# A change to a kernel

A Trainium2 kernel in Tile. Each change is traced through the code before it is run; then its result is given, and at the end why.

## The inputs

From the reference program:

~~~python
D_MODEL = 2048
BATCH = 1
SEQ = 512
DEPTH = 1
N_MIXERS = 4
N_SWA = (DEPTH + 3) // N_MIXERS
N_RWKV = (DEPTH + 2) // N_MIXERS
N_MLSTM = (DEPTH + 1) // N_MIXERS
N_FOX = DEPTH // N_MIXERS
SWA_HEAD_DIM = 64
SWA_HEADS = D_MODEL // SWA_HEAD_DIM
SWA_KV_HEADS = SWA_HEADS // 8
SWA_GROUP = SWA_HEADS // SWA_KV_HEADS
SWA_WIDTH = SWA_HEADS * SWA_HEAD_DIM
SWA_KV_WIDTH = SWA_KV_HEADS * SWA_HEAD_DIM
SWA_IN = 2 * SWA_WIDTH + 2 * SWA_KV_WIDTH
SWA_WINDOW = 128
SWA_BLOCK = 128
REL_BUCKETS = 32
REL_MAX_DIST = 128
RWKV_HEAD_DIM = 64
RWKV_HEADS = D_MODEL // RWKV_HEAD_DIM
RWKV_DECAY_LORA = 96
RWKV_AAA_LORA = 96
RWKV_N_MIX = 6
MLSTM_HEADS = 8
MLSTM_V_DIM = D_MODEL // MLSTM_HEADS
MLSTM_QK_DIM = MLSTM_V_DIM // 2
MLSTM_QK_WIDTH = MLSTM_HEADS * MLSTM_QK_DIM
MLSTM_V_WIDTH = MLSTM_HEADS * MLSTM_V_DIM
MLSTM_IN = 2 * MLSTM_QK_WIDTH + 3 * MLSTM_V_WIDTH + 2 * MLSTM_HEADS
MLSTM_CHUNK = 128
FOX_HEAD_DIM = 64
FOX_HEADS = D_MODEL // FOX_HEAD_DIM
FOX_BLOCK = 128
def setup_inputs(seed=0):
    out = dict(first_inputs(seed))
    for name, value in second_inputs(seed + 1).items():
        if name != "x":
            out[name + "_2"] = value
    return out
def setup_inputs(seed=0):
    import zlib
    import numpy as np
    out = dict(_drawn_inputs(seed))
    spreads = {}
    factors = {'swa_norm': 4.766,
     'swa_q_gain': 8.0,
     'swa_k_gain': 8.0,
     'swa_sinks': 8.0,
     'attn_norm_w_2': 4.489,
     'diff_subln_w_2': 7.967,
     'mla_q_norm_w_2': 8.0,
     'mla_kv_norm_w_2': 8.0,
     'final_norm_w_2': 2.865}
    for name, (base, spread) in spreads.items():
        noise = np.random.default_rng([zlib.crc32(name.encode()), seed]).standard_normal(out[name].shape)
        drawn = base * np.exp(spread * noise) if base else spread * noise
        out[name] = __import__('jax').numpy.asarray(drawn.astype(out[name].dtype))
    for name, factor in factors.items():
        out[name] = (out[name] * factor).astype(out[name].dtype)
    return out
~~~

## The kernel

This version passes the check below. Parts that the changes do not touch are left out, as marked.

~~~python
from contextlib import ExitStack
import math
import concourse.bass as bass
import concourse.tile as tile
from concourse import mybir
from concourse._compat import with_exitstack
from concourse.masks import make_identity
F32 = mybir.dt.float32
F32R = mybir.dt.float32r
ACTF = mybir.ActivationFunctionType
ALU = mybir.AluOpType
AX = mybir.AxisListType
PSUM = bass.MemoryType.PSUM
DRAM = bass.MemoryType.DRAM
D = 2048
KT = 16
S = 512
NTB = 4
# ... lines 19 to 29 left out
def mixer_kernel(ctx, tc, x, rel_bias, swa_norm, w_in1, q_gain, k_gain, sinks, w_out1,
# ... lines 31 to 68 left out
    def pj():
        return ps_pj.tile([128, 512], F32, tag="pj", name="pj")
# ... lines 71 to 80 left out
    ot1_d = dram.tile([KT, 128, S], F32, name="ot1_d")
    ot2_d = dram.tile([KT, 128, S], F32, name="ot2_d")
# ... lines 83 to 100 left out
    class Weights:
# ... lines 102 to 136 left out
        def high(self, u):
            while self.nu < len(self.units) and self.nu <= u:
                r, o, n = self.units[self.nu]
                while self.nr < len(self.raws) and self.nr <= r + RAWB - 2:
                    self.load(self.nr)
                    self.nr += 1
                h = self.pool.tile([128, 512], F32R, tag="wh", name="wh", bufs=self.wb)
                nc.scalar.activation(out=h[:, :n], in_=self.raw_t[r][:, o:o + n], func=ACTF.Copy)
                self.hl[self.nu] = [h, None]
                self.nu += 1
        def low(self, u):
            while self.nl < len(self.units) and self.nl <= u:
                self.high(self.nl)
                r, o, n = self.units[self.nl]
                h = self.hl[self.nl][0]
                l = self.pool.tile([128, 512], F32R, tag="wl", name="wl", bufs=self.wb)
                nc.vector.tensor_tensor(out=l[:, :n], in0=self.raw_t[r][:, o:o + n], in1=f32(h[:, :n]),
                                        op=ALU.subtract)
                self.hl[self.nl][1] = l
                self.nl += 1
        def get(self, ch, k, kmin=None):
# ... lines 158 to 160 left out
            self.low(u)
            if self.nl < self.nu:
                self.low(min(self.nl, lim))
            else:
                self.high(min(self.nu, lim))
# ... lines 166 to 169 left out
    W = Weights()
    class Flow:
# ... lines 172 to 183 left out
        def run_posts(self):
            while self.posts:
                self.posts.pop(0)()
        def feed(self, pieces):
            self.extra.extend(pieces)
        def run_due(self):
            for d in self.later:
                if d[0] <= 0:
                    self.later.remove(d)
                    self.run_posts()
                    d[1]()
                    return
        def unit(self):
            self.run_posts()
# ... lines 198 to 206 left out
        def plan(self, need, units):
            n = 0
            for nd, fn in self.extra:
                if nd == need:
                    break
                n += 1
            self.rate = n / units
        def pump(self):
            need, fn = self.extra.pop(0)
            assert need is None or need in self.done, need
            self.run_posts()
# ... lines 218 to 222 left out
        def flush_later(self):
            while self.later:
                d = min(self.later, key=lambda d: d[0])
                self.later.remove(d)
                self.run_posts()
                d[1]()
            self.run_posts()
# ... lines 230 to 234 left out
    F = Flow()
    def split(h, l, src, scale=None, src_l=None):
        kw = {} if scale is None else {"scale": scale}
        nc.scalar.activation(out=h, in_=src, func=ACTF.Copy, **kw)
        def low():
            if scale is None:
                nc.vector.tensor_tensor(out=l, in0=src, in1=f32(h), op=ALU.subtract)
            else:
                nc.vector.scalar_tensor_tensor(
                    out=l, in0=src, scalar=scale, in1=f32(h), op0=ALU.mult, op1=ALU.subtract)
        F.post(low)
    def k_order(nk, nb):
# ... lines 247 to 251 left out
        return [(k, b, min(k_ for k_, _ in o[i:])) for i, (k, b) in enumerate(o)]
    def proj_n(ch, nk, lhs, outs, evac):
        for k, b, km in k_order(nk, len(outs)):
            wh, wl = W.get(ch, k, km)
# ... lines 256 to 262 left out
    def proj_t(ch, nk, items, keep=False):
        for k, b, km in k_order(nk, len(items)):
            cols, parts, evac = items[b]
            wh, wl = W.get(ch, k, 0 if keep else km)
# ... lines 267 to 278 left out
    c_kv = W.chunk(w_in1[:, 2048:2560], KT, 1, 512)
    c_q = [W.chunk(w_in1[:, g * 512:(g + 1) * 512], KT, 1, 512) for g in range(4)]
    c_g1 = [W.chunk(w_in1[:, 2560 + c * 512:2560 + (c + 1) * 512], KT, 1, 512) for c in range(4)]
    c_o1 = [W.chunk(w_out1[:, c * 512:(c + 1) * 512], KT, 1, 512) for c in range(4)]
    c_cq = W.chunk(w_in2[:, 4096:4608], KT, 1, 512)
    c_ck = W.chunk(w_in2[:, 4608:4928], KT, 1, 320)
    c_pe = W.chunk(uq3[:, :, 128:192], 4, 1, 512)
    c_m, c_dqk, c_dv = {}, {}, {}
    def reg_m(h):
        q = W.chunk(uq3[:, h, 0:128], 4, 4, 128)
        if h % 2 == 0:
            kv = W.chunk(w_ukv[:, h * 256:(h + 2) * 256], 2, 1, 512)
        else:
            kv = W.chunk(w_ukv[:, h * 256:h * 256 + 128], 2, 2, 128)
        c_m[h] = (q, kv)
    def reg_dqk(h):
        c_dqk[h] = W.chunk(a3[:, 0:2, h * 128:(h + 1) * 128], KT, 2, 256)
    def reg_dv(h):
        c_dv[h] = W.chunk(a3[:, 2, h * 128:(h + 1) * 128], KT, 4, 128)
    reg_dqk(0)
    reg_m(0)
    for h in range(8):
        reg_dv(h)
        if h < 7:
            reg_m(h + 1)
            reg_dqk(h + 1)
    c_g2 = [W.chunk(w_in2[:, o:o + 512], KT, 1, 512) for o in (4928, 5440, 3072, 3584)]
    wo2 = [w_out2[1024:2048], w_out2[0:1024]]
    c_o2 = [[W.chunk(w_[:, c * 512:(c + 1) * 512], 8, 1, 512) for w_ in wo2] for c in range(4)]
    identr = const.tile([128, 128], F32R, name="identr")
    ident = f32(identr)
    mhalf = const.tile([128, 8], F32, name="mhalf")
    ones2 = const.tile([128, 2], F32, name="ones2")
    gcols = const.tile([128, 39], F32, name="gcols")
    nsink = const.tile([128, 32], F32, name="nsink")
    gkq = const.tile([128, 64], F32, name="gkq")
    rb2 = const.tile([128, LK], F32, name="rb2")
    rstd1 = const.tile([128, NTB], F32, name="rstd1")
    rstd2 = const.tile([128, NTB], F32, name="rstd2")
    mrstd = const.tile([128, 1], F32, name="mrstd")
    nlam = const.tile([128, 1], F32, name="nlam")
    G1, G2, GQ, GKV, GSUB = 0, 16, 32, 36, 38
    xa = P("xa", side="left")
    xh1 = xa.tile([128, KT, S], F32R, tag="h", name="xh1")
    xl1 = xa.tile([128, KT, S], F32R, tag="l", name="xl1")
    bvec = rb2[:32, :384]
    xs = P("xs", side="right")
    def load_x(c, parts=1):
        t = xs.tile([128, NTB, 512], F32, tag="x", name="xcol", bufs=3)
        n = 512 // parts
        for i in range(parts):
            o = c * 512 + i * n
            nc.sync.dma_start(out=t[:, :, i * n:(i + 1) * n],
                              in_=x[:, o:o + n].rearrange("(t p) c -> p t c", p=128))
        return t
    grow = xs.tile([39, 128], F32, name="grow")
    def load_g(r, ap):
        n = ap.shape[1] // 128
        nc.sync.dma_start(out=grow[r:r + n, :], in_=ap[0].rearrange("(k p) -> k p", p=128))
    load_g(0, swa_norm)
    xc = [xs.tile([128, NTB, 512], F32, tag="x", name="xcol", bufs=3)]
    for i, (a, b) in enumerate(((0, 128), (128, 256), (256, 512))):
        nc.sync.dma_start(out=xc[0][:, :, a:b], in_=x[:, a:b].rearrange("(t p) c -> p t c", p=128))
        if i % 2 == 0:
            W.load(i // 2)
    W.nr = 2
    warm = xs.tile([128, 1], F32, name="warm")
    nc.gpsimd.memset(warm, 0.0)
    nc.scalar.activation(out=warm, in_=warm, func=ACTF.Exp)
    eye = xs.tile([128, 128], F32, name="eye")
    make_identity(nc, eye)
# ... lines 350 to 360 stand in the diff
    ss1 = xs.tile([128, NTB, 4], F32, name="ss1")
    def squares(xcol, c, ss, pool, t):
        junk = pool.tile([128, 512], F32, tag="junk", name="junk", bufs=1)
        nc.scalar.activation(out=junk, in_=xcol[:, t, :], func=ACTF.Square,
                             accum_out=ss[:, t, c:c + 1])
    def x_to_t(xcol, c, i, xh, xl, off, gbase, alt=False):
        k = 4 * c + i
        tp = ps_sc.tile([128, 4, 128], F32, tag="sc", name="xtp") if alt else tpt()
        for t in range(NTB):
            nc.tensor.transpose(tp[:, t, :], xcol[:, t, i * 128:(i + 1) * 128], ident)
        split(xh[:, k, off:off + S], xl[:, k, off:off + S],
              tp.rearrange("p t c -> p (t c)"), gcols[:, gbase + k:gbase + k + 1])
    def row_bcast(dst, col, n=128):
        o = ps_sc.tile([128, 512], F32, tag="sc", name="rbps")
# ... lines 375 to 381 stand in the diff
            load_g(r, ap)
        srow = xs.tile([128, 32], F32, name="srow")
        nc.sync.dma_start(out=srow, in_=sinks[0].partition_broadcast(128))
        gq_t = xs.tile([128, 64], F32, name="gq_t")
        gk_t = xs.tile([128, 64], F32, name="gk_t")
        nc.sync.dma_start(out=gq_t, in_=q_gain[0].partition_broadcast(128))
        nc.sync.dma_start(out=gk_t, in_=k_gain[0].partition_broadcast(128))
        relt = xs.tile([32, 32], F32, name="relt")
        hot = xs.tile([32, 384], F32, name="hot")
        outm = xs.tile([32, 384], F32, name="outm")
        nc.sync.dma_start(out=relt, in_=rel_bias)
        nc.sync.dma_start(out=hot, in_=c_hot)
        nc.sync.dma_start(out=outm, in_=c_out)
        lrow = xs.tile([128, 256], F32, name="lrow")
        nc.sync.dma_start(out=lrow, in_=dlam[0].rearrange("a b -> (a b)").partition_broadcast(128))
        return srow, gq_t, gk_t, relt, hot, outm, lrow
    def spread(g):
        nc.sync.dma_start(
            out=bass.AP(tensor=bd.tensor, offset=bd.offset + g * 8 * 128 * 385,
                        ap=[[128 * 385, 8], [385, 128], [1, 383]]),
            in_=bvec[8 * g:8 * g + 8, 0:383].unsqueeze(1).to_broadcast([8, 128, 383]))
    def misc_c():
        gps = tpt()
        nc.tensor.transpose(gps[:, 0, :39], grow, ident[:39, :39])
        nc.vector.tensor_copy(out=gcols[:, 16:39], in_=gps[:, 0, 16:39])
    def misc_b(srow, gq_t, gk_t, relt, hot, outm, lrow):
        nc.vector.tensor_scalar(out=nsink, in0=srow, scalar1=-1.0, scalar2=None, op0=ALU.mult)
        nc.vector.scalar_tensor_tensor(out=gkq, in0=gq_t, scalar=-0.125, in1=gk_t,
                                       op0=ALU.mult, op1=ALU.mult)
        bps = ps_sc.tile([128, 512], F32, tag="sc", name="bps")
        nc.tensor.matmul(bps[:32, :384], lhsT=relt, rhs=hot, start=True, stop=True)
        nc.vector.scalar_tensor_tensor(out=bvec, in0=bps[:32, :384], scalar=-1.0, in1=outm,
                                       op0=ALU.mult, op1=ALU.add)
        spread(0)
        ljunk = xs.tile([128, 64], F32, name="ljunk")
        ldot = xs.tile([128, 2], F32, name="ldot")
        for i in range(2):
            nc.vector.tensor_tensor(out=ljunk, in0=lrow[:, i * 128:i * 128 + 64],
                                    in1=lrow[:, i * 128 + 64:i * 128 + 128], op=ALU.mult)
            nc.vector.tensor_reduce(out=ldot[:, i:i + 1], in_=ljunk, axis=AX.X, op=ALU.add)
        nc.scalar.activation(out=ldot, in_=ldot, func=ACTF.Exp)
        nc.vector.tensor_tensor(out=nlam, in0=ldot[:, 1:2], in1=ldot[:, 0:1], op=ALU.subtract)
        nc.vector.tensor_scalar(out=nlam, in0=nlam, scalar1=-LAM0, scalar2=None, op0=ALU.add)
    sq_done = set()
# ... lines 426 to 433 stand in the diff
            mi = misc_a()
        if k == 10:
# ... lines 436 to 449 stand in the diff
            ssr = xs.tile([128, NTB], F32, name="ssr")
            nc.vector.tensor_reduce(out=ssr, in_=ss1, axis=AX.X, op=ALU.add)
            rsqrt_mean(rstd1, ssr, D)
        F.run_posts()
        for b in range(NTB):
            ah = xh1[:, k, b * 128:(b + 1) * 128]
            al = xl1[:, k, b * 128:(b + 1) * 128]
# ... lines 457 to 462 stand in the diff
    phase({ACT})
    p1 = P("p1", side="right")
    kth = p1.tile([128, 4, S], F32R, name="kth")
    ktl = p1.tile([128, 4, S], F32R, name="ktl")
    vt = [p1.tile([128, 4, 2, 64], F32R, name=f"v{t}") for t in range(NTB)]
    def hstat():
        return p1.tile([128, 8], F32, tag="st", name="st", bufs=4)
    def qn_t():
        return p1.tile([128, 512], F32, tag="qn", name="qn", bufs=4)
    def qs_t():
        return p1.tile([128, 8, 2, 64], F32R, tag="qs", name="qs", bufs=4)
    kn_all = p1.tile([128, 4, 256], F32, tag="p", name="kn_all", bufs=2)
    for t in range(NTB):
        ps = kv_ps[t]
        nc.scalar.activation(out=kn_all[:, t, :], in_=ps[:, 0:256], func=ACTF.Copy, scale=rstd1[:, t:t + 1])
        split(vt[t][:, :, 0, :], vt[t][:, :, 1, :], ps[:, 256:512].rearrange("p (g d) -> p g d", g=4),
              rstd1[:, t:t + 1])
    def k_norm(t):
        kn = kn_all[:, t, :]
        kn3 = kn.rearrange("p (g d) -> p g d", g=4)
        sq = qn_t()
        nc.scalar.activation(out=sq[:, :256], in_=kn, func=ACTF.Square)
        st = hstat()
        nc.vector.tensor_reduce(out=st[:, :4], in_=sq[:, :256].rearrange("p (g d) -> p g d", g=4),
                                axis=AX.X, op=ALU.add)
        rsqrt_mean(st[:, :4], st[:, :4], 64)
        nc.vector.tensor_tensor(out=kn3, in0=kn3, in1=gkq.unsqueeze(1).to_broadcast([128, 4, 64]),
                                op=ALU.mult)
        nc.vector.tensor_tensor(out=kn3, in0=kn3,
                                in1=st[:, :4].unsqueeze(2).to_broadcast([128, 4, 64]), op=ALU.mult)
        kd = qs_t()
        ks = kd.rearrange("p (e g) d c -> p e g d c", e=2)
        for d in range(2):
            nc.scalar.activation(out=ks[:, 0, :, d, :], in_=kn3, func=ACTF.Copy)
        for d in range(2):
            nc.vector.tensor_tensor(out=ks[:, 1, :, d, :], in0=kn3, in1=f32(ks[:, 0, :, d, :]),
                                    op=ALU.subtract)
        def tr(e, dst):
            tp = tpt()
            for g in range(4):
                nc.tensor.transpose(tp[:, g, :].bitcast(F32R),
                                    ks[:, e, g].rearrange("p a b -> p (a b)"), identr)
            if e == 0:
                nc.scalar.activation(out=dst[:, :, t * 128:(t + 1) * 128], in_=tp, func=ACTF.Copy)
            else:
                nc.vector.tensor_copy(out=dst[:, :, t * 128:(t + 1) * 128], in_=tp)
        F.defer(6, lambda: tr(0, kth))
        F.defer(7, lambda: tr(1, ktl))
        if t + 1 < NTB:
            F.defer(8, lambda: k_norm(t + 1))
    F.defer(4, lambda: k_norm(0))
    qts = {}
    biases = {}
    def swa_bias(g):
        for i in range(2):
            b = p1.tile([128, 4, 256], F32, tag="bias", name="bias", bufs=4)
            h0 = 8 * g + 4 * i
            nc.sync.dma_start(
                out=b,
                in_=bass.AP(tensor=bd.tensor, offset=bd.offset + h0 * 128 * 385 + 127,
                            ap=[[384, 128], [128 * 385, 4], [1, 256]]))
            biases[g, i] = b
    def swa_q(g):
        ps = [pj() for _ in range(NTB)]
        def evac(t):
# ... lines 528 to 559 left out
        proj_n(c_q[g], KT, lambda k, b: (xh1[:, k, b * 128:(b + 1) * 128],
                                         xl1[:, k, b * 128:(b + 1) * 128]), ps, evac)
    def swa_pieces():
# ... lines 563 to 611 left out
        def s2(n, kb):
# ... lines 613 to 617 left out
            for b in range(4):
                nc.tensor.transpose(tp[:, b, :], st[n]["p"][:, b, kb * 128:(kb + 1) * 128], ident)
# ... lines 620 to 631 left out
            tmp = p1.tile([64, 4, 128], F32, tag="otmp", name="otmp", bufs=1)
            nc.scalar.activation(out=tmp.rearrange("p a b -> p (a b)"), in_=o[64:128, :], func=ACTF.Copy)
            ot = p1.tile([128, 2, 128], F32, tag="ot", name="ot", bufs=2)
            o4 = o.rearrange("p (k a c) -> p k a c", k=2, a=2)
            t4 = tmp.rearrange("p (k a) c -> p k a c", a=2)
            def fin():
                for a in range(2):
                    nc.vector.tensor_tensor(out=ot[64 * a:64 * a + 64], in0=o4[0:64, :, a, :],
                                            in1=t4[:, :, a, :], op=ALU.add)
                kt0 = h0 // 2
                F.defer(2, lambda: nc.sync.dma_start(
                    out=ot1_d[kt0:kt0 + 2, :, t * 128:(t + 1) * 128].rearrange("k p c -> p k c"), in_=ot))
            F.post(fin)
            del st[n]
        out_p = []
        N = len(items)
        for n in range(N + 2):
            cur = n < N
            need = ("q", items[n][0], items[n][1]) if cur else None
            prev = 1 <= n <= N
            def first(n=n, cur=cur, prev=prev):
                if cur:
                    s1(n, 0)
                if prev:
                    norm(n - 1)
            out_p.append((need, first))
            if n >= 2:
                out_p.append((None, lambda n=n: s3(n - 2)))
            if cur:
                out_p.append((None, lambda n=n: s1(n, 1)))
            if prev:
                out_p.append((None, lambda n=n: s2(n - 1, 0)))
            if prev and items[n - 1][1] > 0:
                out_p.append((None, lambda n=n: s2(n - 1, 1)))
        return out_p
    swa_bias(0)
    F.feed(swa_pieces())
    F.rate = 0.6
    for g in range(4):
        if g < 3:
            F.defer(36, lambda g=g: spread(g + 1))
        swa_q(g)
    def gate_evac(ps, rb, o, c, h, l, pool, wait):
        gs = pool.tile([128, 512], F32, tag="gs", name="gs", bufs=4)
        th = pool.tile([128, 512], F32, tag="th", name="th", bufs=4)
        nc.vector.tensor_tensor(out=gs, in0=ps, in1=rb, op=ALU.mult)
        nc.scalar.activation(out=th, in_=gs, func=ACTF.Tanh, scale=0.5)
        def rest():
            nc.vector.scalar_tensor_tensor(out=gs, in0=th, scalar=1.0, in1=gs, op0=ALU.add, op1=ALU.mult)
            nc.vector.scalar_tensor_tensor(out=gs, in0=o, scalar=c, in1=gs, op0=ALU.mult, op1=ALU.mult)
            split(h, l, gs)
        F.defer(wait, rest)
    og = {}
    def gate1(c):
        ps = [pj() for _ in range(4)]
        def load():
            og["o"] = og["gp"].tile([128, 4, S], F32, tag="oin", name="oin", bufs=2)
            nc.sync.dma_start(out=og["o"], in_=ot1_d[4 * c:4 * c + 4].rearrange("k p c -> p k c"))
        def evac(m):
            if c == 0 and m == 0:
                F.flush()
                P.close("p1")
                og["p"] = P("og1", side="right")
                og["h"] = og["p"].tile([128, KT, S], F32R, name="ogh1")
                og["l"] = og["p"].tile([128, KT, S], F32R, name="ogl1")
                og["gp"] = P("gp1", side="right")
# ... lines 698 to 704 stand in the diff
                              [(ps[m], lambda k: (xh1[:, k, :], xl1[:, k, :]))],
                              lambda m=m: evac(m)) for m in range(4)])
    for t in range(NTB):
        F.defer(12 + t, lambda t=t: row_bcast(rb2[:, t * 128:(t + 1) * 128], rstd1[:, t:t + 1]))
    F.rate = 1.1
    phase({ACT})
    for c in range(4):
        gate1(c)
    P.close("xa")
    xb = P("xb", side="left")
    xh2 = xb.tile([128, KT, LK], F32R, tag="h", name="xh2")
    xl2 = xb.tile([128, KT, LK], F32R, tag="l", name="xl2")
    XR = {}
    def open_xr():
        F.flush_later()
        P.close("gp1")
        XR["p"] = P("xr", side="right")
        XR["ss"] = XR["p"].tile([128, NTB, 4], F32, name="ss2")
        XR[0] = load_r(0)
        meta_in()
    def load_r(c):
        xr = XR["p"].tile([128, NTB, 512], F32, tag="xr", name="xr", bufs=2)
        nc.sync.dma_start(out=xr, in_=x[:, c * 512:(c + 1) * 512].rearrange("(t p) c -> p t c", p=128))
        return xr
    def meta_in():
        xr_p = XR["p"]
        mt = xr_p.tile([16, D], F32, name="mt")
        nc.sync.dma_start(out=mt, in_=meta)
        mss = xr_p.tile([16, 1], F32, name="mss")
        mjunk = xr_p.tile([16, D], F32, name="mjunk")
        def rest():
            nc.scalar.activation(out=mjunk, in_=mt, func=ACTF.Square, accum_out=mss)
            rsqrt_mean(mrstd[:16], mss, D, rows=16)
            mps = ps_tp.tile([128, KT, 16], F32, tag="tp", name="mps")
            for k in range(KT):
                nc.tensor.transpose(mps[:, k, :], mt[:, k * 128:(k + 1) * 128], ident[:16, :16])
            mg = xr_p.tile([128, KT, 16], F32, name="mg")
            nc.vector.tensor_tensor(
                out=mg, in0=mps, in1=gcols[:, G2:G2 + 16].unsqueeze(2).to_broadcast([128, KT, 16]),
                op=ALU.mult)
            split(xh2[:, :, 0:16], xl2[:, :, 0:16], mg)
            row_bcast(rb2[:, 0:16], mrstd, 16)
        F.defer(20, rest)
    def out1(c):
        if c:
            XR[c] = load_r(c)
        ps = [pj() for _ in range(NTB)]
        def evac(t):
            xr_p, ss2, xr = XR["p"], XR["ss"], XR[c]
            nc.vector.tensor_tensor(out=xr[:, t, :], in0=ps[t], in1=xr[:, t, :], op=ALU.add)
            squares(xr, c, ss2, xr_p, t)
            if t == NTB - 1:
                for i in range(4):
                    F.defer(4 + 2 * i, lambda i=i: x_to_t(xr, c, i, xh2, xl2, META, G2))
                if c == 3:
                    F.defer(13, finish)
                F.defer(14, lambda: nc.sync.dma_start(
                    out=x1_d[:, c * 512:(c + 1) * 512].rearrange("(t p) c -> p t c", p=128), in_=xr))
        def finish():
            ssr2 = XR["p"].tile([128, NTB], F32, name="ssr2")
            nc.vector.tensor_reduce(out=ssr2, in_=XR["ss"], axis=AX.X, op=ALU.add)
            rsqrt_mean(rstd2, ssr2, D)
            F.defer(6, lambda: [row_bcast(rb2[:, 16 + t * 128:16 + (t + 1) * 128], rstd2[:, t:t + 1])
                                for t in range(NTB)])
        proj_n(c_o1[c], KT, lambda k, b: (og["h"][:, k, b * 128:(b + 1) * 128],
# ... lines 770 to 776 left out
    def tok(k, b):
        c = slice(META + b * 128, META + (b + 1) * 128)
# ... lines 779 to 813 left out
    cq_ps = [pj() for _ in range(NTB)]
    def cq_evac(t):
# ... lines 816 to 828 left out
        if t == NTB - 1:
            for k in range(4):
                def tr(k=k):
                    tp = tpt()
                    for t_ in range(NTB):
                        nc.tensor.transpose(tp[:, t_, :], cqn[:, t_, k * 128:(k + 1) * 128], ident)
# ... lines 835 to 837 left out
    proj_n(c_cq, KT, tok, cq_ps, cq_evac)
    ck_ps = [pj() for _ in range(NTB)]
# ... lines 840 to 876 left out
    def ck_tr(k):
# ... lines 878 to 880 left out
        for t in range(NTB):
            nc.tensor.transpose(tp[:, t, :], ckn[:, t, k * 128:(k + 1) * 128], ident)
        c = slice(k * LK + META, (k + 1) * LK)
        split(B2["ckh"][:, c], B2["ckl"][:, c], tp.rearrange("p a b -> p (a b)"), g)
        tp = ps_sc.tile([128, 512], F32, tag="sc", name="cktp")
        nc.tensor.transpose(tp[:, :16], ckn[:16, 4, k * 128:(k + 1) * 128], ident[:16, :16])
        c = slice(k * LK, k * LK + META)
# ... lines 888 to 904 left out
    proj_n(c_ck, KT, tok_m, [p_[:, :320] for p_ in ck_ps + [ck_m]], ck_evac)
    pe_ps = [pj() for _ in range(NTB)]
# ... lines 907 to 947 left out
    def halves(src):
        return [lambda k: src(k, slice(0, HALF)), lambda k: src(k, slice(HALF, LK))]
    def xk(k, c):
        return xh2[:, k, c], xl2[:, k, c]
    def ckx(k, c):
        c = slice(k * LK + c.start, k * LK + c.stop)
        return B2["ckh"][:, c], B2["ckl"][:, c]
    heads = {}
    def mla_proj(h):
# ... lines 957 to 964 left out
        pq = pj()
        proj_t(cq_, 4, [(slice(0, 128), [(pq, lambda k: (B2["cqh"][:, k, :], B2["cql"][:, k, :]))],
                         lambda: split(qh, ql, pq))])
        pk = [pj(), pj()]
        hv = halves(ckx)
        def kev():
            for i in range(2):
                c = slice(i * HALF, (i + 1) * HALF)
                split(kh[:, c], kl[:, c], pk[i][:, :HALF], -1.0)
        proj_t(ckv, 2, [(slice(0, 128), [(pk[i][:, :HALF], hv[i]) for i in range(2)], kev)], keep=h % 2 == 0)
        if h % 2 == 0:
# ... lines 976 to 980 left out
            for b0 in (0, 2, 4):
                pv = pj()
                nb = min(2, 5 - b0)
                for b in range(b0, b0 + nb):
                    o = pv[:, (b - b0) * 256:(b - b0 + 1) * 256].rearrange("p (a c) -> p a c", a=2)
                    for k in range(2):
                        wh, wl = W.get(ckv, k, 0)
                        wh = wh.rearrange("p (a c) -> p a c", a=2)[:, :, 128:]
                        wl = wl.rearrange("p (a c) -> p a c", a=2)[:, :, 128:]
                        if b < 4:
                            ah, al = ckx(k, slice(b * 128, (b + 1) * 128))
                        else:
                            c = slice(2 * LK + 64 * k, 2 * LK + 64 * k + 64)
# ... lines 994 to 1005 left out
    def diff_qk(h):
        half = [slice(0, 64), slice(64, 128)]
        pq = pj()
        pk = [pj(), pj()]
# ... lines 1010 to 1025 left out
        def kev():
            ks = heads["d", h][2]
            t = wide()
            for i in range(2):
                c = slice(i * HALF, (i + 1) * HALF)
# ... lines 1031 to 1033 left out
        proj_t(c_dqk[h], KT, [
            (slice(0, 128), [(pq, lambda k: xk(k, slice(META, LK)))], qev),
            (slice(128, 256), [(pk[i][:, :HALF], hv[i]) for i in range(2)], kev)])
    def diff_v(h):
        p2 = B2["p2"]
        pk = [pj(), pj()]
        hv = halves(xk)
        def ev():
            t = wide()
            for i in range(2):
                c = slice(i * HALF, (i + 1) * HALF)
# ... lines 1045 to 1050 left out
            def tr():
                tp = tpt()
                for b in range(4):
                    nc.tensor.transpose(tp[:, b, :], t[:, b * 128:(b + 1) * 128], ident)
                split(vh[:, 0:4].rearrange("p a b -> p (a b)"), vl[:, 0:4].rearrange("p a b -> p (a b)"),
                      tp.rearrange("p a b -> p (a b)"))
            def tr2():
                tp = tpt()
                nc.tensor.transpose(tp[:64, 0, :], te, ident)
# ... lines 1060 to 1066 left out
        proj_t(c_dv[h], KT, [(slice(0, 128), [(pk[i][:, :HALF], hv[i]) for i in range(2)], ev)])
# ... lines 1068 to 1071 left out
    def attn_pieces():
# ... lines 1073 to 1075 left out
        def s1(n, comp):
# ... lines 1077 to 1084 left out
            qs = slice(j * 128, (j + 1) * 128)
# ... lines 1086 to 1089 left out
            for pi, (a, b) in enumerate(parts):
                sc = ps_sc.tile([128, 512], F32, tag="sc", name="sc2")
                o = sc[:, :b - a]
                if diff:
                    r = slice(64 * comp, 64 * comp + 64)
# ... lines 1095 to 1125 left out
        def s2(n):
# ... lines 1127 to 1136 left out
            if j == 0:
                z = slice(col(3, 256), col(3, 384))
# ... lines 1139 to 1142 left out
            for kb in range(j + 1):
                nc.tensor.transpose(tp[:, kb, :], p[:, kb * 128:(kb + 1) * 128], ident)
# ... lines 1145 to 1150 left out
        def s2b(n):
# ... lines 1152 to 1161 left out
            nc.tensor.transpose(tp[:64, 0, :], pe, ident)
            split(hd["pbh"], hd["pbl"], tp[:64, 0, :].rearrange("p (j c) -> p j c", j=4)[:, :, 16:32])
        def s3(kind, h, part):
# ... lines 1165 to 1170 left out
            for kb in ((0, 1), (2, 3))[part]:
                q0 = min(kb, 2) * 128
                c = slice(col(kb, q0), col(kb, S))
                mm(o[:, q0:], vh[:, kb, :], pth[:, c], kb == 0, False)
                mm(o[:, q0:], vh[:, kb, :], ptl[:, c], False, False)
                mm(o[:, q0:], vl[:, kb, :], pth[:, c], False, False)
            if part == 0:
                return
            oc = o.rearrange("p (j c) -> p j c", j=4)[:, :, 112:128]
            mm(oc, vh[:64, 4, :], pbh, False, False)
            mm(oc, vh[:64, 4, :], pbl, False, False)
            mm(oc, vl[:64, 4, :], pbh, False, True)
            F.done.add(("s3", kind, h))
            ot = wide()[:, :S]
            nc.scalar.activation(out=ot, in_=o, func=ACTF.Copy)
            if kind == "d":
                sq = B2["p2"].tile([128, LK], F32, tag="p", name="sq2", bufs=4)
                nc.scalar.activation(out=sq[:, :S], in_=ot, func=ACTF.Square)
                hd["sq"] = sq
            F.defer(3, lambda: nc.sync.dma_start(out=ot2_d[h + (8 if kind == "m" else 0)], in_=ot))
        def s4(h):
            sq = st["d", h]["sq"]
            sp = ps_sc.tile([128, 512], F32, tag="sc", name="sqs")
            for j in range(4):
                nc.tensor.matmul(sp[:, 2 * j:2 * j + 2], lhsT=sq[:, j * 128:(j + 1) * 128], rhs=ones2,
                                 start=True, stop=True)
            def fin():
                ssq = small("ssq", bufs=2)
                nc.vector.tensor_copy(out=ssq, in_=sp[:, 0:8].rearrange("p (a b) -> p a b", b=2)[:, :, 0])
                rsqrt_mean(B2["rsub"][:, 4 * h:4 * h + 4], ssq, 128)
            F.post(fin)
        out_p = []
        N = len(items)
        for n in range(N + 3):
            cur = items[n] if n < N else None
            prev = items[n - 1] if 1 <= n <= N else None
            old = items[n - 2] if 2 <= n <= N + 1 else None
            older = items[n - 3] if n >= 3 else None
            def first(n=n, cur=cur, prev=prev):
                if cur:
                    s1(n, 0)
                if prev:
                    norm(n - 1)
            out_p.append(((cur[0], cur[1]) if cur else None, first))
            hend = old and old[2] == 3
            if hend:
                out_p.append((None, lambda o=old: s3(o[0], o[1], 0)))
            if cur and cur[0] == "d":
                out_p.append((None, lambda n=n: s1(n, 1)))
            if hend:
                out_p.append((None, lambda o=old: s3(o[0], o[1], 1)))
            if prev:
                out_p.append((None, lambda n=n: s2(n - 1)))
                if prev[2] == 3:
                    out_p.append((None, lambda n=n: s2b(n - 1)))
            if older and older[2] == 3 and older[0] == "d":
                out_p.append((None, lambda o=older: s4(o[1])))
        return out_p
    phase({ACT})
    F.feed(attn_pieces())
    F.rate = 0.0
    F.defer(28, open_p2)
    diff_qk(0)
    mla_proj(0)
    for h in range(8):
# ... lines 1236 to 1242 stand in the diff
    def sub_rows():
        tp = tpt()
        nc.tensor.transpose(tp[:32, 0, :], B2["rsub"], ident)
        rsr = const.tile([32, 128], F32, name="rsr")
        nc.vector.tensor_copy(out=rsr, in_=tp[:32, 0, :])
        nc.sync.dma_start(out=rs_d, in_=rsr)
    def gate2(c):
        ps = [pj() for _ in range(4)]
        def load():
            gp = G["gp"]
            r0 = (4 * c + 8) % 16
            G["o"] = gp.tile([128, 4, S], F32, tag="oin", name="oin2", bufs=2)
            nc.sync.dma_start(out=G["o"], in_=ot2_d[r0:r0 + 4].rearrange("k p c -> p k c"))
            if c >= 2:
                G["r"] = gp.tile([128, 4, S], F32, tag="rsb", name="rsb", bufs=1)
                for m in range(4):
                    src = rs_d[4 * (r0 + m):4 * (r0 + m) + 4, :].rearrange("a b -> (a b)")
                    nc.sync.dma_start(out=G["r"][:, m, :], in_=src.partition_broadcast(128))
                o, r = G["o"], G["r"]
                for m in range(4):
                    F.defer(16 + 3 * m, lambda m=m: nc.vector.tensor_tensor(
                        out=o[:, m, :], in0=o[:, m, :], in1=r[:, m, :], op=ALU.mult))
        def evac(m):
            if c == 0 and m == 0:
                F.flush()
                sub_rows()
                P.close("ms", "p2", "p2c")
                ogp = P("og2", side="right")
                G["h"] = ogp.tile([128, KT, S], F32R, name="ogh2")
                G["l"] = ogp.tile([128, KT, S], F32R, name="ogl2")
                G["sw"] = ogp.tile([128, 1], F32, name="sw")
                nc.vector.tensor_scalar(out=G["sw"], in0=gcols[:, GSUB:GSUB + 1],
                                        scalar1=(1.0 - LAM0) * 0.5, scalar2=None, op0=ALU.mult)
                G["gp"] = P("gp2", side="right")
                load()
            k = 4 * c + m
            row = (k + 8) % 16
            gate_evac(ps[m], rb2[:, META:], G["o"][:, m, :], G["sw"] if row < 8 else 0.5,
                      G["h"][:, k, :], G["l"][:, k, :], G["gp"], 7 if c == 0 else 4)
        if c:
            F.defer(20, load)
# ... lines 1284 to 1290 stand in the diff
    P.close("xb")
    fin = P("fin", side="left")
    hf = fin.tile([128, NTB, D], F32, name="hf")
    fb = fin.tile([128, D], F32, name="fb")
    ss3 = fin.tile([128, NTB, 5], F32, name="ss3")
    sr3 = fin.tile([128, NTB], F32, name="sr3")
    nc.sync.dma_start(out=fb, in_=fnorm.partition_broadcast(128))
    def open_ring():
        F.flush_later()
        P.close("gp2")
        W.pool, W.wb = P("wr", side="right"), KT
    def out2(c):
        cs = slice(c * 512, (c + 1) * 512)
        def evac(t, o, a, b):
            d = hf[:, t, a:b]
            nc.vector.tensor_tensor(out=d, in0=o, in1=d, op=ALU.add)
            junk = fin.tile([128, 512], F32, tag="junk", name="junk", bufs=2)
            i = c if b - a == 512 else 3 + (a - 1536) // 256
            nc.scalar.activation(out=junk[:, :b - a], in_=d, func=ACTF.Square, accum_out=ss3[:, t, i:i + 1])
            if b == D:
                last(t, 4 if b - a == 512 else 5)
            nc.vector.tensor_tensor(out=d, in0=d, in1=fb[:, a:b], op=ALU.mult)
        def last(t, n):
            s1 = sr3[:, t:t + 1]
            nc.vector.tensor_reduce(out=s1, in_=ss3[:, t, :n], axis=AX.X, op=ALU.add)
# ... lines 1316 to 1329 stand in the diff
            r = slice(t * 128, (t + 1) * 128)
            ah, al = G["h"][:, k, r], G["l"][:, k, r]
            mm(o, ah, wh, k == 0, False)
            mm(o, ah, wl, False, False)
            mm(o, al, wh, False, k == KT - 1)
            if k == KT - 1:
                evac(t, o, c * 512 + a, c * 512 + b)
            F.unit()
        if c < 3:
            ps = [pj() for _ in range(NTB)]
            for k, t, km in k_order(KT, NTB):
                part(ps[t], k, t, km, 0, 512)
            return
        for t, a, b in [(0, 0, 512), (1, 0, 512), (2, 0, 512), (3, 0, 256), (3, 256, 512)]:
            o = pj()
            for k in range(KT):
                part(o[:, :b - a], k, t, 0, a, b)
    for c in range(4):
        cs = slice(c * 512, (c + 1) * 512)
        nc.sync.dma_start(out=hf[:, :, cs], in_=x1_d[:, cs].rearrange("(t p) c -> p t c", p=128))
    F.defer(14, open_ring)
    for c in range(4):
        out2(c)
    F.flush_later()
    phase(None)
    P.close("fin", "wr", "og2", "ps_tp", "ps_sc", "ps_pj", "w", "const", "dram")
def _constants():
    import numpy as np
    f = np.float32
    dist = np.arange(128)
    df = np.maximum(dist, 1).astype(f)
    large = 16 + (np.log(df / f(16)) / f(math.log(8.0)) * f(16)).astype(np.int32)
    bucket = np.where(dist < 16, dist, np.minimum(large, 31))
    hot = np.zeros((32, 384), f)
    outm = np.full((32, 384), BIG, f)
    for d in range(128):
        hot[bucket[d], 255 - d] = 1.0
        outm[:, 255 - d] = 0.0
    rel = np.arange(128)[:, None] + 400 - np.arange(LK)[None, :]
    relm = np.where(rel >= 0, rel, BIG).astype(f)
    mask = np.where(rel >= 0, 0.0, BIG).astype(f)
    inv = (np.float64(10000.0) ** (-np.arange(32) / 32.0)).astype(f)
    ang = (np.arange(LK, dtype=f)[:, None] * inv[None, :]).astype(np.float64)
    return [("hot", hot), ("outm", outm), ("rel", relm), ("mask", mask),
            ("cos", np.cos(ang).astype(f)), ("sin", np.sin(ang).astype(f))]
_INS = ["x", "rel_bias", "swa_norm", "swa_w_in", "swa_q_gain", "swa_k_gain", "swa_sinks", "swa_w_out",
        "meta_tokens_2", "attn_norm_w_2", "w_in_2", "diff_lambda_2", "diff_subln_w_2",
        "mla_q_norm_w_2", "w_uq_2", "mla_kv_norm_w_2", "w_ukv_2", "w_out_2", "final_norm_w_2"]
def kernel(**inputs):
    import numpy as _np
    import concourse.bacc as _bacc
    import concourse.tile as _tile
    from concourse import mybir as _mybir
    from concourse.bass_utils import run_bass_kernel_spmd as _run
    nc = _bacc.Bacc("TRN2", target_bir_lowering=False, num_devices=1)
    arrays, args = {}, []
    pairs = [(n, _np.ascontiguousarray(inputs[n])) for n in _INS] + _constants()
    for name, a in pairs:
        arrays[f"in_{name}_dram"] = a
        args.append(nc.dram_tensor(f"in_{name}_dram", a.shape, _mybir.dt.from_np(a.dtype), kind="ExternalInput").ap())
    args.append(nc.dram_tensor("out_0_dram", (1, 512, 2048), _mybir.dt.float32, kind="ExternalOutput").ap())
    with _tile.TileContext(nc) as tc:
        mixer_kernel(tc, *args)
    r = _run(nc, [arrays], core_ids=[0])
    return r.results[0]["out_0_dram"]
~~~

## The check

Each version is built for the chip and then run in the instruction-level simulator with its race detector on. The run must end, and the outputs must be finite and agree with the reference within bounds. A version can fail by a data race, a semaphore race, a deadlock, NaN or inf, wrong values, a read of memory that it has not written, or a refusal by the build. The simulator fills memory that was never written with NaN and refuses most reads of bytes that still belong to an earlier tile. Tile gives a tile its slot at its first write; tiles of one tag take their slots in the order in which the code first writes them, while other ready work may be reordered; a deadlock over slots is found when the kernel is built.

## Change 1, to the kernel above

~~~diff
--- before.py
+++ after.py
@@ -350,11 +350,11 @@
     nc.vector.memset(mhalf, -0.5)
     nc.vector.memset(ones2, 1.0)
     nc.vector.tensor_copy(out=identr, in_=eye)
-    warm_ps = pj().rearrange("p (a b) -> p a b", b=128)
+    kv_ps = [pj() for _ in range(NTB)]
     def warm_up(n):
         for i in range(n):
-            nc.tensor.transpose(warm_ps[:, i % 4, :], ident, ident)
-    warm_up(14)
+            nc.tensor.transpose(kv_ps[3][:, 0:128], ident, ident)
+    warm_up(10)
     gps = tpt()
     nc.tensor.transpose(gps[:, 0, :16], grow[:16], ident[:16, :16])
     nc.vector.tensor_copy(out=gcols[:, 0:16], in_=gps[:, 0, :16])
@@ -375,7 +375,6 @@
         nc.tensor.matmul(o[:, :n], lhsT=col[:n].to_broadcast([n, 128]), rhs=ident[:n, :n],
                          start=True, stop=True)
         nc.scalar.activation(out=dst, in_=o[:, :n], func=ACTF.Copy)
-    kv_ps = [pj() for _ in range(NTB)]
     bd = bm_d[0:1, 0:1]
     def misc_a():
         for r, ap in ((16, attn_norm), (32, qnorm), (36, kvnorm), (38, subln)):
@@ -426,8 +425,11 @@
     for c in range(1, 3):
         xc.append(load_x(c))
     x_to_t(xc[0], 0, 0, xh1, xl1, 0, G1)
+    W.high(0)
+    warm_up(5)
+    F.run_posts()
+    W.low(0)
     x_to_t(xc[0], 0, 1, xh1, xl1, 0, G1, True)
-    F.run_posts()
     for k in range(KT):
         if k == 2:
             xc.append(load_x(3))
@@ -436,14 +438,15 @@
             misc_b(*mi)
         if k == 11:
             misc_c()
+        F.run_posts()
         W.get(c_kv, k)
         wh, wl = W.get(c_kv, k)
         nx = k + 2
-        if nx < KT:
+        if 2 < nx < KT:
             x_to_t(xc[nx // 4], nx // 4, nx % 4, xh1, xl1, 0, G1, nx % 2 == 1)
-        if k < 12:
-            for q in ((k * 4) // 3, (k * 4) // 3 + 1):
-                if q < 16 and q not in sq_done:
+        if 0 < k < 12:
+            for q in range(min(16, k * 4 // 3 + 2)):
+                if q not in sq_done:
                     sq_done.add(q)
                     squares(xc[q // 4], q // 4, ss1, xs, q % 4)
         if k == 13:
@@ -457,6 +460,8 @@
             mm(kv_ps[b], ah, wh, k == 0, False)
             mm(kv_ps[b], ah, wl, False, False)
             mm(kv_ps[b], al, wh, False, k == KT - 1)
+            if k == 0 and b == 1:
+                x_to_t(xc[0], 0, 2, xh1, xl1, 0, G1)
             if b % 2:
                 W.get(c_kv, k)
     P.close("xs")
@@ -698,7 +703,7 @@
                 load()
             k = 4 * c + m
             gate_evac(ps[m], rb2[:, :S], og["o"][:, m, :], 0.5, og["h"][:, k, :], og["l"][:, k, :], og["gp"],
-                      7 if c == 0 else 4)
+                      9 if c == 0 else 4)
         if c:
             F.defer(20, load)
         proj_t(c_g1[c], KT, [(slice(m * 128, (m + 1) * 128),
@@ -1236,7 +1241,7 @@
         F.plan(("d", h), 15)
         diff_v(h)
         if h < 7:
-            F.plan(("m", h + 1), 34 + 4 + 2 + 3 * (h % 2))
+            F.plan(("m", h + 1), 40 + 3 * (h % 2))
             mla_proj(h + 1)
             diff_qk(h + 1)
     G = {}
@@ -1284,7 +1289,7 @@
         proj_t(c_g2[c], KT, [(slice(m * 128, (m + 1) * 128),
                               [(ps[m], lambda k: xk(k, slice(META, LK)))],
                               lambda m=m: evac(m)) for m in range(4)])
-    F.plan(None if False else ('end',), 60)
+    F.plan(("end",), 55)
     phase({ACT})
     for c in range(4):
         gate2(c)
@@ -1316,14 +1321,16 @@
             rsqrt_mean(s1, s1, D)
             F.defer(2, lambda: scale(t, s1))
         def scale(t, s1):
+            n = 4 if t < NTB - 1 else 2
             for q in range(4):
                 d = hf[:, t, q * 512:(q + 1) * 512]
                 if q % 2:
                     nc.scalar.activation(out=d, in_=d, func=ACTF.Copy, scale=s1)
-                    nc.sync.dma_start(out=out[t * 128:(t + 1) * 128, (q - 1) * 512:(q + 1) * 512],
-                                      in_=hf[:, t, (q - 1) * 512:(q + 1) * 512])
                 else:
                     nc.vector.tensor_scalar(out=d, in0=d, scalar1=s1, scalar2=None, op0=ALU.mult)
+                if (q + 1) % n == 0:
+                    cs = slice((q + 1 - n) * 512, (q + 1) * 512)
+                    nc.sync.dma_start(out=out[t * 128:(t + 1) * 128, cs], in_=hf[:, t, cs])
         def part(o, k, t, km, a, b):
             wh, wl = W.get(c_o2[c][k // 8], k % 8, km - k // 8 * 8)
             wh, wl = wh[:, a:b], wl[:, a:b]
~~~

### Trace

1. The hunks, in order.
 - `warm_ps` goes. `kv_ps` (four `pj` tiles) is created earlier, and `warm_up` transposes into `kv_ps[3][:, 0:128]`, 10 times instead of 14.
 - The old `kv_ps` line goes.
 - Before the loop, `W.high(0)`, `warm_up(5)`, `F.run_posts()` and `W.low(0)` come between the first two `x_to_t` calls. The `run_posts` after the second goes.
 - In the loop, `F.run_posts()` is added before `W.get`, `nx` must exceed 2, and `squares` gets a new range that skips k=0.
 - `x_to_t(xc[0], 0, 2, ...)` moves into k=0, after b=1.
 - `gate1` wait is 9 instead of 7 for c=0.
 - One `F.plan` constant is rewritten and another goes from 60 to 55.
 - `scale` stores 2048 columns at once, or 1024 for t=3.

2. Name and bytes of the warm-up. `ident` is `f32(identr)`, and `identr` is written by `tensor_copy(out=identr, in_=eye)` above the first call. The output is F32 [128,128] in a [128,512] F32 tile, which is 512 of 2048 bytes in one bank. `x_to_t` does the same kind of fp32 transpose with the same `ident`. The operands are legal.

3. Does warm-up data get into the kv sums? The transposes leave numbers and set bits in columns 0 to 127 of `kv_ps[3]`. The first real write there is `mm(kv_ps[b], ah, wh, k == 0, False)` at k=0, b=3, with the start flag over all 512 columns. The Trainium skill's PSUM page says that a first matmul clears the bits over its bank and quadrants and overwrites. Both `warm_up` calls are above the loop and write the same tile, so tracked write-after-write dependences put them before it. TensorE matmuls also complete in program order, by the skill's TensorE page. The identity residue is overwritten.

4. Slots of tag `pj`. The old order of first writes was `warm_ps`, then kv 0, 1, 2, 3. The new order is kv 3, 0, 1, 2. No other `pj()` is printed between creation and the loop's end: `misc_b`, `row_bcast` and alternate `x_to_t` use `ps_sc`, and the rest use `tpt()`. So four tiles are live, where the old code already held four kv tiles at once. Could the first `swa_q` tile wait on kv 3, evacuated last? Its readers are the `kn_all` copy and `split`, whose `low` is posted and run by a later `F.unit`. These are ScalarE and VectorE instructions that need `rstd1` and the kv sums, nothing from `swa_q`. The scheduler can issue them while the matmul waits, so there is no cycle.

5. Weights ahead of the loop. `W.nr = 2` follows `W.load(0)` and `W.load(1)`. Chunk `c_kv` is registered first, so unit 0 belongs to it. `high(0)` writes `wh` and sets nu=1. `low(0)` calls `high(0)` again, where `self.nu <= u` is 1 <= 0, false. It then subtracts and sets nl=1. At k=0, `W.get` calls `low(u)`, which finds nl=1 and does nothing, then takes `high(min(self.nu, lim))`. The old first `get` left the same counters before that branch. Unit 0 is converted once. Part of `get` is left out, but its printed state is the same.

6. Low halves of x, by trip.
 - Before the loop: x_to_t 0 posts low 0, and `run_posts` emits it. x_to_t 1 posts low 1.
 - k=0: the new `run_posts` emits low 1. nx=2 fails `2 < nx`. The matmuls read `xh1[:, 0]` and `xl1[:, 0]`, both written. After b=1, x_to_t 2 writes `xh1[:, 2]` and posts low 2.
 - k=1: `run_posts` emits low 2. nx=3 is transposed, and the later `run_posts` emits low 3. Column 1 is read.
 - k=2: column 2 is read, both halves written during earlier trips.
 - k=7: nx=9, taken from `xc[2]`, posted and run in the same trip.
 - k=13: nx=15. k=14 and 15 transpose nothing.
 Each column 0 to 15 is produced once and read after it in code order. No post remains at `P.close("xs")`.

7. The transpose in the middle of k=0. It writes a `tp` tile, a different PSUM tile from the open kv groups. Two live tiles never share a bank, so its start flag cannot clear kv bits. Its evacuation on ScalarE and VectorE reads that bank only. Tile orders these by tracked accesses.

8. `squares` by hand: `range(min(16, k * 4 // 3 + 2))` with `sq_done`. k=1 gives 0, 1, 2; k=2 gives 3; k=3 gives 4, 5; k=6 gives 8, 9; k=9 gives 12, 13; k=10 gives 14; k=11 gives 15. All 16 columns of `ss1` are written before `tensor_reduce` at k=13. `xc[3]` is appended at k=2, long before q=12.

9. Tag `x`, three buffers. `xc[3]` takes the slot of `xc[0]`, whose last reader in code is `squares` q=3 at k=2, after `load_x(3)`. Does that lock up? The square needs `xc[0]` and the `junk` buffer, not `xc[3]`. In the old formula q=3 also first came at k=2. The store into the slot waits for a reader that is free to run.

10. `gate1` with 9. `rest` reads `gs`, `th` and the captured `o`, and writes columns of `og["h"]` and `og["l"]` that `out1` reads. `gs` and `th` have four buffers for four evacuations per chunk. Nine units after chunk 0's last evacuation falls inside chunk 1's 64 units. `oin` has two buffers and the next load is deferred 20.

11. The plans. 34 + 4 + 2 is 40, so that line is unchanged in value. The `("end",)` key was already the value of the conditional expression; only the rate rises to n/55. Could `pump` now hit `assert need is None or need in self.done`? The lines of `unit` are left out. The swa pieces are fed at rate 0.6 before `swa_q(0)` has produced any q, though, and the passing run does not assert there, so pumping must respect needs. `F.flush()` at the first `gate2` evacuation still empties the rest before `P.close`.

12. `scale`. For t=0 to 2, n=4: only q=3 stores, with `cs` = 0:2048, after all four multiplies in code. For t=3, n=2: q=1 stores 0:1024 and q=3 stores 1024:2048. Every output column is stored once. `cs` is assigned locally before use. The DMA reads bytes written by both ScalarE and VectorE, and Tile places waits on both.

13. Weighing. No read lost its writer, no slot order closes a cycle, and the arithmetic is the same. The riskiest new access is the warm-up write into `kv_ps[3]`, a live accumulator; `mm(kv_ps[b], ah, wh, k == 0, False)` overwrites it whole. The version is expected to pass.

Verdict before the run: it passes the check (chance of passing: 93 in 100).

### Result

The version passed the check.

## Why change 1 passed

A near version read memory that it had not written, or went out of bounds:

~~~text
RuntimeError: Attempt to read data for sbuf tensor ss1_134 (id: 25) accessed memory that's partially uninitialized
~~~

From that version to this one (the hunks that bear on the fault; 7 others are left out):

~~~diff
--- before.py
+++ after.py
@@ -446,6 +446,6 @@
             x_to_t(xc[nx // 4], nx // 4, nx % 4, xh1, xl1, 0, G1, nx % 2 == 1)
         if 0 < k < 12:
-            for q in ((k * 4) // 3, (k * 4) // 3 + 1):
-                if q < 16 and q not in sq_done:
+            for q in range(min(16, k * 4 // 3 + 2)):
+                if q not in sq_done:
                     sq_done.add(q)
                     squares(xc[q // 4], q // 4, ss1, xs, q % 4)
~~~

The easiest place to break is `ss1`. The change guards `squares` with `if 0 < k < 12`, so trip k=0 no longer runs it, and the passing kernel's k=0 wrote q=0 and 1. The new `for q in range(min(16, k * 4 // 3 + 2))` starts at 0, so k=1 emits q=0, 1, 2; later trips add the rest, with q=15 at k=11. All 16 values per partition exist before `tensor_reduce(out=ssr, in_=ss1, ...)` at k=13.

The near version had the same guard but kept `((k * 4) // 3, (k * 4) // 3 + 1)`. Its first trip, k=1, gives 1 and 2, and no later trip gives 0. So `ss1[:, 0, 0:1]` is never written, while the other 15 are. That fits "partially uninitialized" on `ss1_134`; the message names no instruction, so the reader is likely that `tensor_reduce`, its only printed reader.

The deciding rule is the check's: memory never written may not be read by most instructions, a `tensor_reduce` among them. In the kernel before the change, `if k < 12` included k=0, which protected the two-value tuple. The warm-up into `kv_ps[3]` is safe because the first `mm` at `k == 0` carries the start flag; the Trainium skill's PSUM page says such a matmul clears the bits and overwrites. The chip was not run.

The trace in hindsight. The forecast was right. Step 8 decided it: its recount of `squares` puts q=0 in trip k=1 and q=15 in k=11, which closes the hole the near version fell into. The pass settles the slot-order doubts of steps 4 and 9, since a deadlock over slots is found when the kernel is built, and the overwrite in step 3 for the simulator only. Steps 5, 10 and 11 rested partly on left-out lines: the start of `get`, how `unit` counts deferred work, and when it calls `pump`.

To carry over. When a guard drops the first trip of a loop that fills a buffer piecewise, list every index the remaining trips still produce and compare it with what the later whole-buffer reduction reads.
